# A change to a kernel

A Trainium2 kernel in Tile. Each change is traced through the code before it is run; then its result is given, and at the end why.

## The inputs

From the reference program:

~~~python
D_MODEL = 1024
BATCH = 1
SEQ = 256
DEPTH = 2
DEC_BATCH = 8
DEC_SEQ = 4
PAST_LEN = 2048
PAGE_SIZE = 128
SWA_HEADS = 8
SWA_KV_HEADS = 2
SWA_HEAD_DIM = 64
SWA_WINDOW = 128
ROPE_DIM = SWA_HEAD_DIM // 4
ROPE_THETA = 500000.0
LRU_WIDTH = 512
LRU_BLOCKS = 8
LRU_BLOCK_W = LRU_WIDTH // LRU_BLOCKS
LRU_CONV_W = 4
LRU_C = 8.0
GLA_HEADS = 4
GLA_DK = 64
GLA_DV = 128
GLA_RANK = 16
GLA_TAU = 16.0
GLA_CHUNK = 32
N_MEM = 256
MEM_HEADS = 4
MEM_HEAD_DIM = 128
D_FF = 2816
FFN_CONV_W = 3
EPS = 1e-6
NEG = -1e30
F32 = jnp.float32
SWA_Q = SWA_HEADS * SWA_HEAD_DIM
SWA_KV = SWA_KV_HEADS * SWA_HEAD_DIM
SWA_GROUP = SWA_HEADS // SWA_KV_HEADS
GLA_K = GLA_HEADS * GLA_DK
GLA_V = GLA_HEADS * GLA_DV
MEM_W = MEM_HEADS * MEM_HEAD_DIM
IN_SPLITS = (SWA_Q, SWA_KV, SWA_KV, LRU_WIDTH, LRU_WIDTH, GLA_K, GLA_K, GLA_V, GLA_V, GLA_RANK, D_MODEL, D_MODEL, D_MODEL)
IN_COLS = sum(IN_SPLITS)
kernel_name = 'hybrid_swa_rglru_gla_memxattn_convffn_step'
~~~

The reference program's inputs, by name, type and shape:

~~~text
x_prompt: float32 [1, 256, 1024]
x_sample: float32 [8, 4, 1024]
cache_swa_k: float32 [2, 8, 128, 2, 64]
cache_swa_v: float32 [2, 8, 128, 2, 64]
state_lru_h: float32 [2, 8, 512]
state_lru_conv: float32 [2, 8, 3, 512]
state_gla_s: float32 [2, 8, 4, 64, 128]
cache_mem_k: float32 [2, 8, 256, 4, 128]
cache_mem_v: float32 [2, 8, 256, 4, 128]
state_ffn_conv: float32 [2, 8, 2, 5632]
mem_prompt: float32 [1, 256, 1024]
norm_mix_g: float32 [2, 1024]
w_in: float32 [2, 1024, 6416]
swa_qn_g: float32 [2, 64]
swa_kn_g: float32 [2, 64]
swa_sink: float32 [2, 8]
lru_conv_w: float32 [2, 4, 512]
lru_conv_b: float32 [2, 512]
lru_wa: float32 [2, 8, 64, 64]
lru_ba: float32 [2, 512]
lru_wx: float32 [2, 8, 64, 64]
lru_bx: float32 [2, 512]
lru_lambda: float32 [2, 512]
gla_wa2: float32 [2, 16, 256]
gla_ba: float32 [2, 256]
gla_on_g: float32 [2, 128]
w_branch_a: float32 [2, 512, 1024]
w_branch_b: float32 [2, 512, 1024]
w_branch_c: float32 [2, 512, 1024]
w_out: float32 [2, 1024, 1024]
norm_x_g: float32 [2, 1024]
norm_mem_g: float32 [2, 1024]
x_wq: float32 [2, 1024, 512]
x_wk: float32 [2, 1024, 512]
x_wv: float32 [2, 1024, 512]
x_qn_g: float32 [2, 128]
x_kn_g: float32 [2, 128]
x_wo: float32 [2, 512, 1024]
norm_ffn_g: float32 [2, 1024]
ffn_w_up: float32 [2, 1024, 5632]
ffn_conv_w: float32 [2, 3, 5632]
ffn_conv_b: float32 [2, 5632]
ffn_w_down: float32 [2, 2816, 1024]
~~~

## The kernel

This version passes the check below. Parts that the changes do not touch are left out, as marked.

~~~python
from contextlib import ExitStack
import numpy as np
import concourse.bass as bass
import concourse.tile as tile
from concourse import mybir
from concourse._compat import with_exitstack
F32 = mybir.dt.float32
F32R = mybir.dt.float32r
I32 = mybir.dt.int32
AF = mybir.ActivationFunctionType
ALU = mybir.AluOpType
AX = mybir.AxisListType
P = 128
L = 2
D = 1024
KD = D // P
NP_ = 256
NB = 8
NS = 4
T = NP_ + NB * NS
TB = 96
EPS = 1e-6
NEG = -1e30
I_Q, I_K, I_V, I_XB, I_YB, I_QC, I_KC, I_VC, I_RC, I_G = 0, 4, 5, 6, 10, 14, 16, 18, 22, 26
N_IN = I_G + 24
FT = 22
C_GM, C_GX, C_GF, C_GMEM = 0, 8, 16, 24
C_QN, C_KN, C_SKP, C_SKS = 32, 33, 34, 42
C_LCW, C_LCB, C_LBA, C_LBX, C_LAM = 43, 59, 63, 67, 71
C_GBA, C_GON, C_XQN, C_XKN = 75, 77, 78, 79
C_FCW, C_FCB = 80, 212
C_QNP = 256
N_PRM = 257
FIRST = 5000
AHEAD = 600
RATE = [
    dict(swa=2, gla=2), dict(swa=4, gla=2), dict(swa=4, gla=2), dict(swa=4, gla=2), dict(swa=4, gla=2.5),
    dict(swa=4, gla=3, lru=3), dict(swa=4, gla=3, lru=3), dict(swa=4, gla=3, lru=3),
    dict(gla=3, lru=3), dict(gla=3, lru=4), dict(gla=4), dict(gla=4),
]
_CONST = dict(ident=P, one32=32, two32=32, ones=1, perm=P, sel=4 * P, rc=T, rs=T, m0=P, m1=2 * P, ms=132, mb=2 * NB, gm=P,
              gs=32, rst=T, kb=NB)
N_URGENT = P + 65
_OFF = {}
N_CONST = 0
for _k, _n in _CONST.items():
    _OFF[_k] = N_CONST
    N_CONST += _n
WL = 3 + NP_ + NB * 7
WO = WL - 3
WF = 2 + NP_ + NB * 6
WFO = WF - 2
@with_exitstack
def trunk(ctx: ExitStack, tc: tile.TileContext, a: dict):
    nc = tc.nc
    V, A, PE, G = nc.vector, nc.scalar, nc.tensor, nc.gpsimd
    cp = ctx.enter_context(tc.tile_pool(name="cp", bufs=1))
    wp = ctx.enter_context(tc.tile_pool(name="wp", bufs=4))
    sp = ctx.enter_context(tc.tile_pool(name="sp", bufs=15))
    kp = ctx.enter_context(tc.tile_pool(name="kp", bufs=5))
    gp = ctx.enter_context(tc.tile_pool(name="gp", bufs=8))
    tp = ctx.enter_context(tc.tile_pool(name="tp", bufs=3))
    mp = ctx.enter_context(tc.tile_pool(name="mp", bufs=2, space=bass.MemoryType.PSUM))
    ps_ = ctx.enter_context(tc.tile_pool(name="ps", bufs=4, space=bass.MemoryType.PSUM))
    uid, loads = [0], [0]
    def nm(s):
        uid[0] += 1
        return f"{s}{uid[0]}"
    def s5(dt=F32):
        return sp.tile([P, 4 * WL], dt, tag="s5", name=nm("s5"))
    def s5t(dt=F32):
        return s5(dt)[:, : 4 * T].rearrange("p (k t) -> p k t", t=T)
    def s5v(n, w, dt=F32):
        return s5(dt)[:, : n * w].rearrange("p (k t) -> p k t", t=w)
    def s4(n, w):
        return kp.tile([P, 1024], F32, tag="s4", name=nm("s4"))[:, : n * w].rearrange("p (k t) -> p k t", t=w)
    def sm(shape, tag, bufs=3, dt=F32):
        return tp.tile(shape, dt, tag=tag, bufs=bufs, name=nm(tag))
    def m1(n=T, dt=F32):
        return tp.tile([P, T], dt, tag="m1", bufs=8, name=nm("m1"))[:, :n]
    def g2(w):
        return gp.tile([P, 2, WF], F32, tag="g", name=nm("g")).rearrange("p k t -> p (k t)")[:, :w]
    def psm():
        return ps_.tile([P, 512], F32, tag="sm", name=nm("sm"))
    def pmm():
        return mp.tile([P, 2, 512], F32, tag="mm", name=nm("mm"))
    X = cp.tile([P, KD, T], F32, name="X")
    prm = cp.tile([P, L, N_PRM], F32, name="prm")
    cst = cp.tile([P, N_CONST], F32, name="cst")
    with tc.high_priority(FIRST):
        warm = cp.tile([P, 2], F32, name="warm")
        V.memset(warm, 0.0)
        A.activation(warm[:, 1:2], warm[:, 0:1], AF.Exp)
        nc.sync.dma_start(prm[:, 0, :KD], a["prm"][:, 0, :KD])
        nc.sync.dma_start(X[:, 0:2, :], a["x"][:, 0:2, :])
# ... lines 96 to 101 left out
    nc.sync.dma_start(prm[:, 1], a["prm"][:, 1])
    def cc(k, rows=P):
        return cst[0:rows, _OFF[k] : _OFF[k] + _CONST[k]]
    ident = cc("ident")
    ones = cc("ones")
    xh = cp.tile([P, KD, T], F32R, name="xh")
    xl = cp.tile([P, KD, T], F32R, name="xl")
    sp8 = cp.tile([P, L, 4], F32, name="sp8")
    rm = cp.tile([P, 2], F32, name="rm")
    rmb = cp.tile([P, NP_], F32, name="rmb")
    def weights(src, ahead=AHEAD):
        n = src.shape[1]
        loads[0] += 1
        with tc.high_priority(FIRST * 3 // 4 if loads[0] == 1 else ahead):
            st = wp.tile([P, 1024], F32, tag="wst", bufs=4, name=nm("wst"))
            hi = wp.tile([P, 1024], F32R, tag="whi", bufs=3, name=nm("whi"))
            lo = wp.tile([P, 1024], F32R, tag="wlo", bufs=3, name=nm("wlo"))
            nc.sync.dma_start(st[:, :n], src)
            A.copy(hi[:, :n], st[:, :n])
            V.tensor_sub(lo[:, :n], st[:, :n], hi[:, :n].bitcast(F32))
        return hi, lo
    pace = dict(rates={}, chains={}, credit={})
    def tick():
        for c, n in pace["rates"].items():
            if c in pace["chains"]:
                pace["credit"][c] = pace["credit"].get(c, 0.0) + n / 4
                while pace["credit"][c] >= 1:
                    pace["credit"][c] -= 1
                    pace["chains"][c].step(1)
    def mm3(out, wh, wl, bh, bl, first, last):
        PE.matmul(out, wh, bh, start=first, stop=False)
        PE.matmul(out, wh, bl, start=False, stop=False)
        PE.matmul(out, wl, bh, start=False, stop=last)
    def proj(out, src, nk, bh, bl):
        hi, lo = weights(src)
        for k in range(nk):
            w = slice(k * P, (k + 1) * P)
            mm3(out, hi[:, w], lo[:, w], bh(k), bl(k), k == 0, k == nk - 1)
            if k % 4 == 3:
                tick()
    def split(hi, lo, src):
        A.copy(hi, src)
        V.tensor_sub(lo, src, hi.bitcast(F32))
    def rsqrt(ss, shape, scale):
        n = int(np.prod(shape[1:]))
        def t_(tag):
            t = sm([P, 32], tag)[: shape[0], :n]
            return t if len(shape) == 2 else t.rearrange("p (a b) -> p a b", a=shape[1])
        v, y, t = t_("rv"), t_("ry"), t_("rt")
        V.tensor_scalar(v, ss, scale, EPS, ALU.mult, ALU.add)
        V.tensor_scalar(y.bitcast(I32), v.bitcast(I32), -0.5, 1597463007.0, ALU.mult, ALU.add)
        for _ in range(3):
            V.tensor_mul(t, y, y)
            V.scalar_tensor_tensor(t, t, -0.5, v, ALU.mult, ALU.mult)
            V.scalar_tensor_tensor(y, t, 1.5, y, ALU.add, ALU.mult)
        return y
    def flip(src, n, bw):
        pt = psm()
        for b in range(n):
            PE.transpose(pt[:bw, b * P : (b + 1) * P], src[:, b * bw : (b + 1) * bw], ident)
        return pt[:bw, : n * P].rearrange("p (b j g) -> p b j g", j=4, g=32)
    def norm_prep(l, col):
        pss = psm()
        for k in range(KD):
            g = prm[:, l, col + k : col + k + 1]
            A.activation(xh[:, k, :], X[:, k, :], AF.Copy, scale=g)
            V.scalar_tensor_tensor(xl[:, k, :], X[:, k, :], g, xh[:, k, :].bitcast(F32), ALU.mult, ALU.subtract)
        for k in range(KD):
            sq = m1()
            if loads[0]:
                A.activation(sq, X[:, k, :], AF.Square)
            else:
                G.tensor_mul(sq, X[:, k, :], X[:, k, :])
            q = 32 * (k % 4)
            PE.matmul(pss[q : q + 32, :T], cc("one32"), sq, start=(k < 4), stop=(k >= 4), skip_group_check=True)
        ss = m1()
        A.copy(ss, pss[:, :T])
        pt = flip(ss, 3, TB)
        sr = sm([P, 3], "sr")[:TB]
        V.tensor_reduce(sr, pt[:, :, :, 0], AX.X, ALU.add)
        r = rsqrt(sr, [TB, 3], 1.0 / D)
        pb = psm()
        for b in range(3):
            PE.transpose(pb[:, b * TB : (b + 1) * TB], r[:, b : b + 1].to_broadcast([TB, P]), ident[:TB, :TB])
        rbc = sm([P, T], "rbc", 2)
        A.copy(rbc, pb[:, :T])
        return rbc
    def bc(ap, n):
        return ap.unsqueeze(1).to_broadcast([ap.shape[0], n, ap.shape[1]])
    def head_norm(src, n, ng, scale, nt=T, bw=TB):
        sq = s5()[:, : n * nt].rearrange("p (j t) -> p j t", t=nt)
        A.activation(sq, src, AF.Square)
        pss = psm()
        for j in range(n):
            PE.matmul(pss[32 * j : 32 * j + 32, :nt], cc("one32") if ng == 1 else cc("two32"), sq[:, j], start=True,
                      stop=True, skip_group_check=True)
        yield
        ss = m1(nt)
        A.copy(ss[: 32 * n], pss[: 32 * n, :nt])
        nb = nt // bw
        pt = psm()
        for b in range(nb):
            PE.transpose(pt[:bw, b * P : b * P + 32 * n], ss[: 32 * n, b * bw : (b + 1) * bw], ident[: 32 * n, : 32 * n])
        yield
        cols = pt[:bw, : nb * P].rearrange("p (b j g) -> p b j g", j=4, g=32)[:, :, :n, :ng]
        v = sm([P, 32], "rc")[:bw, : nb * n * ng]
        V.tensor_copy(v.rearrange("p (b j g) -> p b j g", j=n, g=ng), cols)
        r = rsqrt(v, [bw, nb * n * ng], scale)
        yield
        return r
    def spread(r, n, j):
        pb = psm()
        for b in range(3):
            o = b * n + j
            PE.transpose(pb[:, b * TB : (b + 1) * TB], r[:, o : o + 1].to_broadcast([TB, P]), ident[:TB, :TB])
        return pb[:, :T]
    def spread2(r, n):
        pr = psm()
        for b in range(3):
            PE.transpose(pr[: 2 * n, b * TB : (b + 1) * TB], r[:, b * 2 * n : (b + 1) * 2 * n], ident[:TB, :TB])
        rows = m1()[: 2 * n]
        A.copy(rows, pr[: 2 * n, :T])
        def on_rows(j):
            pb = psm()
            PE.matmul(pb[:, :T], cc("sel", 2 * n)[:, j * P : (j + 1) * P], rows, start=True, stop=True)
            return pb[:, :T]
        return on_rows
    def sample(ap):
        return ap.rearrange("p (b s) -> p b s", s=NS)
    def diag(ap):
        return ap.rearrange("p h (b x) -> p h b x", x=36)[:, :, :, :NS]
    def derived():
        lam = prm[:, :, C_LAM : C_LAM + 4]
        e_ = sm([P, L, 4], "sl0", 1)
        d_ = sm([P, L, 4], "sl1", 1)
        q_ = sm([P, L, 4], "sl2", 1)
        A.activation(e_, lam, AF.Abs)
        A.activation(e_, e_, AF.Exp, scale=-1.0)
        V.tensor_scalar(d_, e_, 2.0, None, ALU.add)
        V.reciprocal(d_, d_)
        V.tensor_mul(d_, e_, d_)
        V.tensor_mul(q_, d_, d_)
        V.tensor_scalar(e_, q_, 1.0 / 17.0, None, ALU.mult)
        for n in (15, 13, 11, 9, 7, 5, 3):
            V.scalar_tensor_tensor(e_, e_, 1.0 / n, q_, ALU.add, ALU.mult)
        V.scalar_tensor_tensor(e_, e_, 1.0, d_, ALU.add, ALU.mult)
        V.tensor_scalar(d_, lam, -1.0, 0.0, ALU.mult, ALU.max)
        V.tensor_scalar(e_, e_, -16.0, None, ALU.mult)
        V.scalar_tensor_tensor(sp8, d_, -8.0, e_, ALU.mult, ALU.add)
    def swa(l, Q, KV):
        kf, vf = KV[:, 0, :], KV[:, 1, :]
        pv = psm()
        for b in range(2):
            PE.transpose(pv[:, b * P : (b + 1) * P], vf[:, b * P : (b + 1) * P], ident)
        PE.transpose(pv[:32, 2 * P : 3 * P], vf[:, NP_:T], ident)
        vt = m1(2 * P).rearrange("p (b d) -> p b d", d=P)
        vs = m1(P)[:32]
        A.copy(vt, pv[:, : 2 * P].rearrange("p (b d) -> p b d", d=P))
        A.copy(vs, pv[:32, 2 * P : 3 * P])
        sq = s5t()
        A.activation(sq, Q, AF.Square)
        pq = psm()
        for b in range(2):
            for j in range(4):
                o = b * 8 + j * 2
                PE.matmul(pq[:, o : o + 2], sq[:, j, b * P : (b + 1) * P], cc("two32")[:, :2], start=True, stop=True)
        sblk = m1(2 * P)
        G.memset(sblk, 0.0)
        sb5 = sblk.rearrange("p (b v j s) -> p b v j s", b=NB, v=2, j=4)
        for kv in range(2):
            rows = slice(kv * 64, kv * 64 + 64)
            G.tensor_copy(sb5[rows, :, kv, :, :], sq[rows, :, NP_:T].rearrange("p j (b s) -> p b j s", s=NS))
        for g in range(2):
            PE.matmul(pq[:, 16 + g : 17 + g], sblk[:, g * P : (g + 1) * P], ones, start=True, stop=True)
        rk = yield from head_norm(KV[:, 0:1, :], 1, 2, 1.0 / 64)
        k_rows = spread2(rk, 1)
        rq = rsqrt(pq[:, :18], [P, 18], 1.0 / 64)
        rqs = sm([P, 2], "rqs", 1)
        rqh = sm([P, 2, 2, 4], "rqh", 1)
        V.tensor_scalar(rqh, rq[:, :16].rearrange("p (b j v) -> p b v j", b=2, v=2), 0.125, None, ALU.mult)
        V.tensor_scalar(rqs, rq[:, 16:18], 0.125, None, ALU.mult)
        yield
        qc, qs_ = m1(), m1()
        V.tensor_scalar(qc, cc("rc"), prm[:, l, C_QN : C_QN + 1], None, ALU.mult)
        V.tensor_scalar(qs_, cc("rs"), prm[:, l, C_QNP : C_QNP + 1], None, ALU.mult)
        def rope(x, c, s):
            pr = psm()
            PE.matmul(pr[:, :T], cc("perm"), x, start=True, stop=True)
            t = m1()
            V.tensor_mul(t, pr[:, :T], s)
            V.tensor_mul(x, x, c)
            V.tensor_add(x, x, t)
        V.scalar_tensor_tensor(kf, kf, prm[:, l, C_KN : C_KN + 1], k_rows(0), ALU.mult, ALU.mult)
        rope(kf, cc("rc"), cc("rs"))
        yield
        for j in range(4):
            rope(Q[:, j, :], qc, qs_)
            yield
        oh, ol = s5t(F32R), s5t(F32R)
        for blk in range(2):
            nk = P * (blk + 1)
            qs = slice(blk * P, (blk + 1) * P)
            sink = prm[:, l, C_SKP : C_SKP + 8]
            mask = cc("m1") if blk else cc("m0")
            mx = sm([P, 8], "mx")
            den = sm([P, 8], "den")
            es = sm([P, 8], "es")
            pp = []
            for kv in range(2):
                rows = slice(kv * 64, kv * 64 + 64)
                pt = s5v(4, 2 * P)
                pp.append(pt)
                hb = 2 if blk else 4
                for j0 in range(0, 4, hb):
                    pscore = psm()
# ... lines 317 to 319 left out
                    for j in range(j0, j0 + hb):
                        sc = pscore[:, (j - j0) * nk : (j - j0 + 1) * nk]
                        V.tensor_tensor_reduce(out=pt[:, j, :nk], in0=sc, in1=mask,
                                               scale=rqh[:, blk, kv, j : j + 1], scalar=-3e38, op0=ALU.add,
                                               op1=ALU.max, accum_out=mx[:, kv * 4 + j : kv * 4 + j + 1])
                    yield
            V.tensor_tensor(mx, mx, sink, ALU.max)
            V.tensor_sub(es, sink, mx)
            V.tensor_scalar(mx, mx, -1.0, None, ALU.mult)
            A.activation(es, es, AF.Exp)
            for kv in range(2):
                for j in range(4):
                    h = kv * 4 + j
                    A.activation(pp[kv][:, j, :nk], pp[kv][:, j, :nk], AF.Exp, bias=mx[:, h : h + 1],
                                 accum_out=den[:, h : h + 1])
                yield
            V.tensor_add(den, den, es)
            V.reciprocal(den, den)
            po = psm()
            for kv in range(2):
# ... lines 340 to 343 left out
                ptt = s5v(2, 4 * P)
                for kb in range(blk + 1):
                    ptr = psm()
                    for j in range(4):
                        PE.transpose(ptr[:, j * P : (j + 1) * P], pp[kv][:, j, kb * P : (kb + 1) * P], ident)
                    if kb == 0:
                        A.copy(ptt[:, kb, :], ptr)
                    else:
                        V.tensor_copy(ptt[:, kb, :], ptr)
                    yield
                for kb in range(blk + 1):
                    PE.matmul(po[rows, :], vt[:, kb, rows], ptt[:, kb, :], start=(kb == 0), stop=(kb == blk))
                yield
            pov = po.rearrange("p (j t) -> p j t", t=P)
            A.copy(oh[:, :, qs], pov)
            V.tensor_sub(ol[:, :, qs], pov, oh[:, :, qs].bitcast(F32))
            yield
# ... lines 361 to 363 left out
        nc.sync.dma_start(vc, a["swav"][l])
        qblk = m1(2 * P)
        G.memset(qblk, 0.0)
        qblk = qblk.rearrange("p (b v j s) -> p b v j s", b=NB, v=2, j=4)
# ... lines 368 to 373 left out
        for b in range(NB):
            r = 32 * (b % 4)
            o = 132 * (b // 4)
            PE.matmul(pscore[r : r + 32, o : o + 132], qblk[:, b].rearrange("p v j s -> p (v j s)"), ks[:, b, :],
                      start=True, stop=True)
        pt = m1(264).rearrange("p (g k) -> p g k", k=132)
        mx = sm([P, 8], "mx")[:, :2]
        den = sm([P, 8], "den")[:, :2]
        es = sm([P, 8], "es")[:, :2]
        for g in range(2):
            V.tensor_tensor_reduce(out=pt[:, g, :], in0=pscore[:, g * 132 : g * 132 + 132], in1=cc("ms"),
                                   scale=rqs[:, g : g + 1], scalar=-3e38, op0=ALU.add, op1=ALU.max, accum_out=mx[:, g : g + 1])
        yield
        sink = prm[:, l, C_SKS : C_SKS + 1]
        V.tensor_scalar(mx, mx, sink, -1.0, ALU.max, ALU.mult)
        A.activation(es, mx, AF.Exp, bias=sink)
        for g in range(2):
            A.activation(pt[:, g, :], pt[:, g, :], AF.Exp, bias=mx[:, g : g + 1], accum_out=den[:, g : g + 1])
        yield
        V.tensor_add(den, den, es)
        V.reciprocal(den, den)
        for g in range(2):
            V.tensor_scalar(pt[:, g, :], pt[:, g, :], den[:, g : g + 1], None, ALU.mult)
        pn = sm([P, 2, NB, NS], "pn", 1)
        mb = cc("mb").rearrange("p (g b) -> p g b", b=NB)
        for g in range(2):
            V.tensor_mul(pn[:, g], pt[:, g, P : P + NS].unsqueeze(1).to_broadcast([P, NB, NS]),
                         mb[:, g].unsqueeze(2).to_broadcast([P, NB, NS]))
        ptr = psm()
        for g in range(2):
            PE.transpose(ptr[:, g * P : (g + 1) * P], pt[:, g, :P], ident)
            PE.transpose(ptr[:32, (2 + g) * P : (3 + g) * P], pn[:, g].rearrange("p b s -> p (b s)"), ident)
        yield
        ptt = m1(2 * P)
        ptn = m1(2 * P)[:32]
        A.copy(ptt, ptr[:, : 2 * P])
        V.tensor_copy(ptn, ptr[:32, 2 * P : 4 * P])
        po = psm()
        PE.matmul(po[:, : 2 * P], vs, ptn, start=True, stop=False, skip_group_check=True)
        for b in range(NB):
            PE.matmul(po[:, b * 32 : b * 32 + 32], vc[:, b, :], ptt[:, b * 32 : b * 32 + 32], start=False, stop=True,
                      skip_group_check=True)
        yield
        os = m1(P).rearrange("p (j t) -> p j t", j=4)
        pov = po[:, : 2 * P].rearrange("p (b v j s) -> p v j b s", v=2, j=4, s=NS)
        for kv in range(2):
            rows = slice(kv * 64, kv * 64 + 64)
            A.copy(os[rows].rearrange("p j (b s) -> p j b s", s=NS), pov[rows, kv])
        split(oh[:, :, NP_:T], ol[:, :, NP_:T], os)
        G.dma_start(a["o_kp"][l], kf[:, P:NP_])
# ... lines 424 to 438 left out
        def s5w():
            return s5v(4, WL)[:, :, :WO]
# ... lines 441 to 464 left out
        A.activation(u, u, AF.Sqrt, scale=-1.0)
# ... lines 466 to 472 left out
        hs = hw[:, :, :WO]
# ... lines 474 to 489 left out
    def gla(l, got):
# ... lines 491 to 506 left out
            V.tensor_tensor_scan(cum, cc("rst"), zc[:, t], 0.0, ALU.mult, ALU.add)
# ... lines 508 to 629 left out
        for b in range(0, NB, 2):
            s0 = g2(512).rearrange("p (b h d) -> p b h d", b=2, h=2)
            nc.sync.dma_start(s0, a["glas"][l, :, b : b + 2])
            for i in range(2):
                for h in range(4):
                    PE.matmul(po[32 * h : 32 * h + 32, :P], qg[:, h, 32 * (b + i) : 32 * (b + i) + 32], s0[:, i, h // 2],
                              start=False, stop=(b + i == NB - 1), skip_group_check=True)
            klm = g2(512).rearrange("p (i d) -> p i d", i=2)
            for i in range(2):
                V.tensor_scalar(klm[:, i], kls, cc("kb")[:, b + i : b + i + 1], None, ALU.mult)
            pk = psm()
            for i in range(2):
# ... lines 642 to 645 left out
            for i in range(2):
                for hp in range(2):
                    V.scalar_tensor_tensor(s0[:, i, hp], s0[:, i, hp], elast[:, hp, 8 + b + i : 9 + b + i],
                                           pk[:, (i * 2 + hp) * P : (i * 2 + hp + 1) * P], ALU.mult, ALU.add)
            G.dma_start(a["o_gs"][l, :, b : b + 2], s0)
            yield
        os = m1(P)
        A.copy(os, po[:, :P])
        ptr = psm()
        PE.transpose(ptr[:, :P], os, ident)
        A.copy(o[:, :, NP_:T], ptr[:, :P].rearrange("p (h t) -> p h t", t=32))
        yield
        r = yield from head_norm(o, 4, 1, 1.0 / P)
# ... lines 659 to 670 left out
    def mem_load(l):
        mh = [s5v(4, NP_, F32R), s5v(4, NP_, F32R)]
        ml = [s5v(4, NP_, F32R), s5v(4, NP_, F32R)]
        pss = psm() if l == 0 else None
        for b in range(2):
            with tc.high_priority(AHEAD):
                raw = wp.tile([P, KD, P], F32, tag="wst", bufs=4, name=nm("raw"))
                nc.sync.dma_start(raw, a["mem"][b])
            bs = slice(b * P, (b + 1) * P)
            for k in range(KD):
                g = prm[:, l, C_GMEM + k : C_GMEM + k + 1]
                hi = mh[k // 4][:, k % 4, bs]
                A.activation(hi, raw[:, k], AF.Copy, scale=g)
                V.scalar_tensor_tensor(ml[k // 4][:, k % 4, bs], raw[:, k], g, hi.bitcast(F32), ALU.mult, ALU.subtract)
            if l == 0:
                sq = s5v(KD, P)
                A.activation(sq, raw, AF.Square)
                for k in range(KD):
                    q = 32 * (k % 4)
                    PE.matmul(pss[q : q + 32, bs], cc("one32"), sq[:, k], start=(k < 4 and b == 0), stop=(k >= 4),
                              skip_group_check=True)
        if l == 0:
            ss = m1(NP_)
            A.copy(ss, pss[:, :NP_])
            pt = flip(ss, 2, P)
            sr = sm([P, 3], "sr")[:, :2]
            V.tensor_reduce(sr, pt[:, :, :, 0], AX.X, ALU.add)
            V.tensor_copy(rm, rsqrt(sr, [P, 2], 1.0 / D))
            pb = psm()
            for b in range(2):
                PE.transpose(pb[:, b * P : (b + 1) * P], rm[:, b : b + 1].to_broadcast([P, P]), ident)
            A.copy(rmb, pb[:, :NP_])
        return mh, ml
    def mem_k(l, mh, ml):
        km = s5v(4, NP_)
        for h in (0, 2):
            pm = pmm()
            for i in range(2):
                proj(pm[:, i, :NP_], a["wk"][l, h + i], KD, lambda k: mh[k // 4][:, k % 4], lambda k: ml[k // 4][:, k % 4])
            with tc.high_priority(AHEAD):
                V.tensor_mul(km[:, h : h + 2], pm[:, :, :NP_], bc(rmb, 2))
        return km
    def mem_k_norm(l, km):
        r = run(head_norm(km, 4, 1, 1.0 / P, NP_, P))
        for h in (0, 2):
            pb = psm()
            for i in range(2):
                for b in range(2):
                    PE.transpose(pb[:, i * NP_ + b * P : i * NP_ + b * P + P],
                                 r[:, b * 4 + h + i : b * 4 + h + i + 1].to_broadcast([P, P]), ident)
            V.scalar_tensor_tensor(km[:, h : h + 2], km[:, h : h + 2], prm[:, l, C_XKN : C_XKN + 1],
                                   pb.rearrange("p (h t) -> p h t", t=NP_), ALU.mult, ALU.mult)
        G.dma_start(a["o_mk"][l], km)
# ... lines 724 to 742 left out
                k0, nk_all = 0, sum(nks)
                for src, nk in zip(srcs(m + i), nks):
                    hi, lo = weights(src)
                    for k in range(nk):
                        todo.append((i, k0 + k, hi[:, k * P : (k + 1) * P], lo[:, k * P : (k + 1) * P]))
                    k0 += nk
            if m == 0 and nk_all == KD:
                todo.sort(key=lambda t: t[1] // 4)
            for i, k, hi, lo in todo:
                mm3(pm[:, i, :T], hi, lo, bh(k), bl(k), k == 0, k == nk_all - 1)
            with tc.high_priority(AHEAD):
                V.tensor_add(X[:, m : m + 2], X[:, m : m + 2], pm[:, :, :T])
            if out is not None:
                nc.sync.dma_start(out[:, m : m + 2], X[:, m : m + 2])
    def load_kc(l, b):
        kc = s4(4, NP_) if b < 5 else s5v(4, NP_)
        nc.sync.dma_start(kc, a["mk"][l, b])
        return kc
    def load_vc(l, b, new):
        if new is g2:
            vc = [g2(512), g2(512)]
        else:
            t = s4(2, 512)
            vc = [t[:, 0], t[:, 1]]
        for m in range(2):
            nc.sync.dma_start(vc[m], a["mv"][l, b, :, m])
        return vc
    def cross(l, mh, ml, kcs, vcs):
        rbc = norm_prep(l, C_GX)
        km = mem_k(l, mh, ml)
        mem_k_norm(l, km)
        Q, sq, qp = s5t(), s5t(), s5t()
        G.memset(qp, 0.0)
        sqs = m1(P)
        for h in (0, 2):
            pm = pmm()
            for i in range(2):
                proj(pm[:, i, :T], a["wq"][l, h + i], KD, lambda k: xh[:, k, :], lambda k: xl[:, k, :])
            hs = slice(h, h + 2)
            with tc.high_priority(AHEAD):
                V.tensor_mul(Q[:, hs], pm[:, :, :T], bc(rbc, 2))
            A.activation(sq[:, hs], Q[:, hs], AF.Square)
            A.activation(Q[:, hs], Q[:, hs], AF.Copy, scale=prm[:, l, C_XQN : C_XQN + 1])
            G.tensor_copy(sqs.rearrange("p (h t) -> p h t", h=4)[:, hs], sq[:, hs, NP_:T])
            G.tensor_copy(diag(qp)[:, hs], Q[:, hs, NP_:T].rearrange("p h (b s) -> p h b s", s=NS))
        pq = psm()
        for b in range(2):
            for h in range(4):
                PE.matmul(pq[:, b * 4 + h : b * 4 + h + 1], sq[:, h, b * P : (b + 1) * P], ones, start=True, stop=True)
        PE.matmul(pq[:, 8:9], sqs, ones, start=True, stop=True)
        A.activation(warm[:, 1:2], sq[:, 3, :1], AF.Exp, scale=0.0)
        r = rsqrt(pq[:, :9], [P, 9], 1.0 / P)
        rq = sm([P, 9], "rq9", 1)
        V.tensor_scalar(rq, r, P ** -0.5, None, ALU.mult)
        vm = s5v(2, 512)
        mem_v(l, 0, vm, psm(), mh, ml)
        pst, pmv = psm(), psm()
        for b in range(NB):
            for h in range(4):
                PE.matmul(pst[32 * h : 32 * h + 32, :NP_], qp[:, h, 32 * b : 32 * b + 32], kcs[b][:, h], start=(b == 0),
                          stop=(b == NB - 1), skip_group_check=True)
        vcs = vcs + [load_vc(l, b, s4) for b in range(4, NB)]
        ptt = [s5v(4, NP_), s5v(4, NP_)]
        pts, nmx, den = [], [], []
        def scores(b):
            ts = slice(b * P, (b + 1) * P)
            pt = s5v(4, NP_)
            mx = sm([P, 8], "mx")[:, :4]
            dn = sm([P, 8], "den")[:, :4]
            pts.append(pt)
            den.append(dn)
            pm = pmm()
            for h in range(4):
                PE.matmul(pm[:, h // 2, (h % 2) * NP_ : (h % 2 + 1) * NP_], Q[:, h, ts], km[:, h], start=True, stop=True)
            ps3 = pm.rearrange("p i (h t) -> p (i h) t", t=NP_)
            f = rq[:, 4 * b : 4 * b + 4]
            for h in (0, 2):
                V.tensor_reduce(mx[:, h : h + 2], ps3[:, h : h + 2], AX.X, ALU.max, negate=True)
            V.tensor_mul(mx, mx, f)
            for h in range(4):
                A.activation(pt[:, h], ps3[:, h], AF.Exp, bias=mx[:, h : h + 1], scale=f[:, h : h + 1],
                             accum_out=dn[:, h : h + 1])
        def flips(b):
            ts = slice(b * P, (b + 1) * P)
            pt, dn = pts[b], den[b]
            V.reciprocal(dn, dn)
            for h in range(4):
                V.tensor_scalar(pt[:, h], pt[:, h], dn[:, h : h + 1], None, ALU.mult)
            for m in range(2):
                ptr = psm()
                for h in range(4):
                    PE.transpose(ptr[:, h * P : (h + 1) * P], pt[:, h, m * P : (m + 1) * P], ident)
                dst = ptt[m][:, :, ts]
                src = ptr.rearrange("p (h t) -> p h t", t=P)
                if m:
                    V.tensor_copy(dst, src)
                else:
                    A.copy(dst, src)
        pss = m1(2 * P)
        mx1 = sm([P, 8], "mx")[:, :1]
        dn1 = sm([P, 8], "den")[:, :1]
        V.tensor_reduce(mx1, pst[:, :NP_], AX.X, ALU.max, negate=True)
        V.tensor_mul(mx1, mx1, rq[:, 8:9])
        A.activation(pss, pst[:, :NP_], AF.Exp, bias=mx1, scale=rq[:, 8:9], accum_out=dn1)
        scores(0)
        V.reciprocal(dn1, dn1)
        V.tensor_scalar(pss, pss, dn1, None, ALU.mult)
        scores(1)
        ptr = psm()
        pp = [s5t(), s5t()]
        for m in range(2):
            G.memset(pp[m], 0.0)
            PE.transpose(ptr[:, m * P : (m + 1) * P], pss[:, m * P : (m + 1) * P], ident)
        for m in range(2):
            V.tensor_copy(diag(pp[m]), ptr[:, m * P : (m + 1) * P].rearrange("p (h b s) -> p h b s", b=NB, s=NS))
# ... lines 858 to 863 left out
        for b in range(NB):
            vcb = vcs[b]
            for m in range(2):
                for h in range(4):
                    PE.matmul(po[32 * h : 32 * h + 32, :P], pp[m][:, h, 32 * b : 32 * b + 32],
                              vcb[m][:, h * P : (h + 1) * P], start=(b == 0 and m == 0), stop=(b == NB - 1 and m == 1),
                              skip_group_check=True)
        os = m1(P)
        A.copy(os, po[:, :P])
        ptr = psm()
        PE.transpose(ptr[:, :P], os, ident)
# ... lines 875 to 883 left out
        for m in range(0, KD, 2):
            hi, lo = weights(a["wo"][l, m // 2], 0 if m == 2 else AHEAD)
            pm = pmm()
            for i in range(2):
# ... lines 888 to 892 left out
    def ffn(l):
        rbc = norm_prep(l, C_GF)
        fhist = s5()[:, : 4 * FT * NB].rearrange("p (f b s) -> p f b s", b=NB, s=2)
        fout = s5()[:, : 2 * FT * (2 + 2 * NB)].rearrange("p (f b) -> p f b", b=2 + 2 * NB)
        nc.sync.dma_start(fhist, a["fconv"][l])
        hh = [s5t(F32R) for _ in range(6)]
        hl = [s5t(F32R) for _ in range(6)]
        for c in range(FT):
# ... lines 901 to 903 left out
            u = gp.tile([P, 2, WF], F32, tag="g", name=nm("u"))
# ... lines 905 to 913 left out
            y = gp.tile([P, 2, WF], F32, tag="g", name=nm("y"))
            for i in range(2):
                f = 2 * c + i
                w = [prm[:, l, C_FCW + f * 3 + j : C_FCW + f * 3 + j + 1] for j in range(3)]
                A.activation(y[:, i, :WFO], u[:, i, 2:], AF.Identity, scale=w[2], bias=prm[:, l, C_FCB + f : C_FCB + f + 1])
                for j in (1, 0):
                    V.scalar_tensor_tensor(y[:, i, :WFO], u[:, i, j : j + WFO], w[j], y[:, i, :WFO], ALU.mult, ALU.add)
            A.activation(y[:, 0, :WFO], y[:, 0, :WFO], AF.Silu)
            h = m1()
            ys = y[:, :, 2 + NP_ :].rearrange("p k (b s) -> p k b s", s=6)
            G.tensor_mul(h[:, :NP_], y[:, 0, :NP_], y[:, 1, :NP_])
# ... lines 925 to 927 left out
        residual(lambda m: [a["down"][l, m][:, : 8 * P], a["down"][l, m][:, 8 * P : 16 * P], a["down"][l, m][:, 16 * P :]],
                 (8, 8, 6), lambda k: hh[k // 4][:, k % 4], lambda k: hl[k // 4][:, k % 4],
                 a["o_x"] if l == L - 1 else None)
    def run(gen):
        while True:
            try:
                next(gen)
            except StopIteration as e:
                return e.value
    class Chain:
        def __init__(self, gen):
            self.gen, self.out, self.done = gen, None, False
        def step(self, n):
            for _ in range(n):
                if self.done:
                    return
                try:
                    next(self.gen)
                except StopIteration as e:
                    self.out, self.done = e.value, True
        def finish(self):
            while not self.done:
                self.step(1)
            return self.out
    def mixers(l):
        rbc = norm_prep(l, C_GM)
        chains, got = {}, {}
        def win(i, n):
            pm = pmm()
            for j in range(n):
                proj(pm[:, j, :T], a["win"][l, i + j], KD, lambda k: xh[:, k, :], lambda k: xl[:, k, :])
            return pm
        def plain(i, n, dst):
            pm = win(i, n)
            with tc.high_priority(AHEAD):
                V.tensor_mul(dst, pm[:, :n, :T], bc(rbc, n))
        pace["chains"] = chains
        pace["credit"] = {}
        def rate(i):
            pace["rates"] = RATE[i]
        Q, KV = s5t(), s5t()
# ... lines 969 to 974 left out
        pm = psm()
        wac = m1(2 * P).rearrange("p (k m) -> p k m", k=KD)
        nc.sync.dma_start(wac, a["wac"][l])
        V.tensor_mul(wac, wac, prm[:, l, C_GM : C_GM + KD].unsqueeze(2).to_broadcast([P, KD, 32]))
        for k in range(KD):
            q = 32 * (k % 4)
            PE.matmul(pm[q : q + 32, :T], wac[:, k], X[:, k, :], start=(k < 4), stop=(k >= 4), skip_group_check=True)
        ac = m1()
        V.tensor_mul(ac, pm[:, :T], rbc)
        got["ac"] = ac
# ... lines 985 to 999 left out
        rate(4)
        hist = sm([P, 4, NB, 3], "lhist", 1)
        nc.sync.dma_start(hist, a["lconv"][l])
        xb = s5().rearrange("p (k t) -> p k t", t=WL)
        xbs = xb[:, :, 3 + NP_ :].rearrange("p k (b s) -> p k b s", s=7)
        G.memset(xb[:, :, 0:3], 0.0)
# ... lines 1006 to 1024 left out
        def gate(x, r):
            rate(r)
            for m in range(0, KD, 2):
                pm = win(I_G + (m // 2) * 6 + x * 2, 2)
                g = gp.tile([P, 2, WF], F32, tag="g", name=nm("g"))[:, :, :T]
                with tc.high_priority(AHEAD):
                    V.tensor_mul(g, pm[:, :, :T], bc(rbc, 2))
                A.activation(g, g, AF.Sigmoid)
                gates[x, m] = g
        bh = [s5t(F32R), s5t(F32R)]
        bl = [s5t(F32R), s5t(F32R)]
        def branch(x, r):
            oh, ol = chains[("swa", "lru", "gla")[x]].finish()
            rate(r)
            for m in range(0, KD, 2):
# ... lines 1040 to 1049 left out
                if x:
                    V.tensor_add(acc[m], acc[m], g)
                else:
                    acc[m] = g
                if x == 2:
# ... lines 1055 to 1064 left out
        kcs = [load_kc(l, b) for b in range(NB)]
        vcs = [load_vc(l, b, g2) for b in range(4)]
        residual(lambda m: [a["wout"][l, m]], (KD,), lambda k: bh[k // 4][:, k % 4], lambda k: bl[k // 4][:, k % 4])
        return mh, ml, kcs, vcs
# ... lines 1069 to 1071 left out
_OUTS = dict(
# ... lines 1073 to 1076 left out
def _constants():
    c = np.zeros((P, N_CONST), np.float32)
    def put(k, x):
        x = np.asarray(x, np.float32)
        c[: x.shape[0], _OFF[k] : _OFF[k] + _CONST[k]] = x
    inv = np.float32(500000.0) ** (-np.arange(8, dtype=np.float32) * np.float32(2.0) / np.float32(16))
    pos = np.concatenate([np.arange(NP_), np.tile(2048 + np.arange(NS), NB)]).astype(np.float32)
    ang = (inv[:, None].astype(np.float32) * pos[None, :]).astype(np.float32)
    rc, rs = np.ones((P, T)), np.zeros((P, T))
    pm = np.zeros((P, P))
    for v in (0, 64):
        rc[v : v + 8], rc[v + 8 : v + 16] = np.cos(ang), np.cos(ang)
        rs[v : v + 8], rs[v + 8 : v + 16] = -np.sin(ang), np.sin(ang)
        for d in range(8):
            pm[v + d + 8, v + d] = 1
            pm[v + d, v + d + 8] = 1
    put("rc", rc)
    put("rs", rs)
    put("perm", pm)
    put("ident", np.eye(P))
    b2 = np.zeros((P, 32))
    b2[:64, 0] = 1
    b2[64:, 1] = 1
    put("two32", b2)
    put("one32", np.ones((P, 32)))
    put("ones", np.ones((P, 1)))
    i, j = np.arange(P)[:, None], np.arange(2 * P)[None, :]
    put("m0", np.where(j[:, :P] <= i, 0.0, NEG))
    rel = i + P - j
    put("m1", np.where((rel >= 0) & (rel <= P), 0.0, NEG))
    s, j = (np.arange(P) % NS)[:, None], np.arange(132)[None, :]
    rel = s + P - j
    put("ms", np.where((rel >= 0) & (rel <= P), 0.0, NEG))
    p = np.arange(P)[:, None, None]
    b, g = np.arange(NB)[None, None, :], np.arange(2)[None, :, None]
    put("mb", (b == g * 4 + p // 32).reshape(P, 2 * NB))
    s, t = np.arange(P)[:, None], np.arange(P)[None, :]
    put("gm", (s // 32 == t // 32) & (s <= t))
    s, t = s[:32], t[:, :32]
    put("gs", (s // 4 == t // 4) & (s <= t))
    rst = np.ones((1, T))
    rst[0, 0:NP_:32] = 0
    rst[0, NP_:T:NS] = 0
    put("rst", np.repeat(rst, P, 0))
    put("kb", np.arange(32)[:, None] // NS == np.arange(NB)[None, :])
    r, cidx = np.arange(8)[:, None, None], np.arange(P)[None, None, :]
    put("sel", (r == 2 * np.arange(4)[None, :, None] + cidx // 64).reshape(8, 4 * P))
    return c
def _tiles(w, ck):
    l, k, n = w.shape
    return w.reshape(l, k // P, P, n // ck, ck).transpose(0, 3, 2, 1, 4).reshape(l, n // ck, P, k // P * ck)
def _cols(x):
    return x.reshape(L, -1, P).transpose(2, 0, 1)
def _lay(i):
    d = {}
    x = np.concatenate([i["x_prompt"].reshape(NP_, D), i["x_sample"].reshape(NB * NS, D)], 0)
    d["x"] = x.reshape(T, KD, P).transpose(2, 1, 0)
    d["mem"] = i["mem_prompt"].reshape(2, P, KD, P).transpose(0, 3, 2, 1)
    d["cst"] = _constants()
    prm = np.zeros((P, L, N_PRM), np.float32)
    def put(c, x):
        prm[:, :, c : c + x.shape[2]] = x
    put(C_GM, _cols(i["norm_mix_g"]))
    put(C_GX, _cols(i["norm_x_g"]))
    put(C_GF, _cols(i["norm_ffn_g"]))
    put(C_GMEM, _cols(i["norm_mem_g"]))
    put(C_QN, _cols(np.tile(i["swa_qn_g"], (1, 2))))
    qp = i["swa_qn_g"]
    put(C_QNP, _cols(np.tile(np.concatenate([qp[:, 8:16], qp[:, :8], qp[:, 16:]], 1), (1, 2))))
    put(C_KN, _cols(np.tile(i["swa_kn_g"], (1, 2))))
    put(C_SKP, np.tile(i["swa_sink"][None], (P, 1, 1)))
    put(C_SKS, np.tile(np.repeat(i["swa_sink"], NS, axis=1), (1, 4)).T[:, :, None])
    put(C_LCW, i["lru_conv_w"].reshape(L, 4, 4, P).transpose(3, 0, 2, 1).reshape(P, L, 16))
    put(C_LCB, _cols(i["lru_conv_b"]))
    put(C_LBA, _cols(i["lru_ba"]))
    put(C_LBX, _cols(i["lru_bx"]))
    put(C_LAM, _cols(i["lru_lambda"]))
    put(C_GBA, _cols(i["gla_ba"]))
# ... lines 1155 to 1162 left out
    cut = np.cumsum([512, 128, 128, 512, 512, 256, 256, 512, 512, 16, D, D])
    q, k, v, xb, yb, qc, kc, vc, rc, ac, ga, gb, gc = np.split(w, cut, axis=2)
    def perm(z, axis):
        s = z.shape
        z = z.reshape(s[:axis] + (2, 4, 64) + s[axis + 1 :])
        return np.swapaxes(z, axis, axis + 1).reshape(s)
    ac = np.concatenate([ac, np.zeros((L, D, 16), np.float32)], axis=2)
    d["wac"] = _tiles(ac, 32).reshape(L, P, KD, 32)
    gates = np.stack([g.reshape(L, D, 4, 2 * P) for g in (ga, gb, gc)], axis=3).reshape(L, D, 3 * D)
    w = np.concatenate([perm(q, 2), k, v, xb, yb, qc, kc, vc, rc, gates], axis=2)
    d["win"] = _tiles(w, P)
    br = np.stack([_tiles(z, 256) for z in (perm(i["w_branch_a"], 1), i["w_branch_b"], i["w_branch_c"])], 1)
# ... lines 1175 to 1201 left out
def _unlay(r):
    x = r["o_x"].transpose(2, 1, 0).reshape(T, D)
    yp, ys = x[:NP_].reshape(1, NP_, D), x[NP_:].reshape(NB, NS, D)
    kp = r["o_kp"].transpose(0, 2, 1).reshape(L, 1, P, 2, 64)
# ... lines 1206 to 1212 left out
    gp = r["o_gp"].transpose(0, 2, 1, 3).reshape(L, 1, 4, 64, P)
    gs = r["o_gs"].transpose(0, 2, 3, 1, 4).reshape(L, NB, 4, 64, P)
    mk = r["o_mk"].transpose(0, 3, 2, 1).reshape(L, 1, NP_, 4, P)
    mv = r["o_mv"].transpose(0, 2, 1, 3).reshape(L, 1, NP_, 4, P)
    fc = r["o_fc"].reshape(L, P, FT, 2, 2 + 2 * NB).transpose(0, 4, 3, 2, 1).reshape(L, 2 + 2 * NB, 2 * FT * P)
    fp, fs = fc[:, None, :2], fc[:, 2:].reshape(L, NB, 2, 2 * FT * P)
    out = (yp, ys, kp, vp, lhp, lcp, gp, mk, mv, fp, ks, vs, lhs, lcs, gs, fs)
    return tuple(np.ascontiguousarray(z) for z in out)
def kernel(**inputs):
# ... lines 1222 to 1226 left out
    for k, v in arrays.items():
        aps[k] = nc.dram_tensor(f"in_{k}", v.shape, mybir.dt.from_np(v.dtype), kind="ExternalInput").ap()
    for k, s in _OUTS.items():
        aps[k] = nc.dram_tensor(k, s, F32, kind="ExternalOutput").ap()
# ... lines 1231 to 1235 left out
~~~

## The check

Each version is built for the chip and then run in the instruction-level simulator with its race detector on. The run must end, and the outputs must be finite and agree with the reference within bounds. A version can fail by a data race, a semaphore race, a deadlock, NaN or inf, wrong values, a read of memory that it has not written, or a refusal by the build. The simulator fills memory that was never written with NaN and refuses most reads of bytes that still belong to an earlier tile. Tile gives a tile its slot at its first write; tiles of one tag take their slots in the order in which the code first writes them, while other ready work may be reordered; a deadlock over slots is found when the kernel is built. The race detector takes semaphore waits and drains, with what follows from them, as order. Queue order serves between TensorE's matmuls and transposes, except in the row-tile case below; on another engine it does not order a compute instruction's write after an earlier compute instruction's read, whatever the distance. It also counts as data races, when nothing orders them, two engines on one PSUM bank and 32-partition quadrant, reads included; two matmuls from different row tiles of one tiling mode into one bank and quadrant; and two Pool instructions in which different Q7 cores both read or both write the same 16 partitions, the cores being counted from each operand's start partition. A wait on an engine's compute instruction covers its earlier compute instructions. Most reads of SBUF or PSUM bytes last written under another tensor's name are refused, padding included.

## Change 1, to the kernel above

~~~diff
--- before.py
+++ after.py
@@ -39,7 +39,7 @@
     dict(gla=3, lru=3), dict(gla=3, lru=4), dict(gla=4), dict(gla=4),
 ]
 _CONST = dict(ident=P, one32=32, two32=32, ones=1, perm=P, sel=4 * P, rc=T, rs=T, m0=P, m1=2 * P, ms=132, mb=2 * NB, gm=P,
-              gs=32, rst=T, kb=NB)
+              gs=32, rst=T, kb=NB, dg=32)
 N_URGENT = P + 65
 _OFF = {}
 N_CONST = 0
@@ -166,14 +166,11 @@
             g = prm[:, l, col + k : col + k + 1]
             A.activation(xh[:, k, :], X[:, k, :], AF.Copy, scale=g)
             V.scalar_tensor_tensor(xl[:, k, :], X[:, k, :], g, xh[:, k, :].bitcast(F32), ALU.mult, ALU.subtract)
-        for k in range(KD):
-            sq = m1()
-            if loads[0]:
-                A.activation(sq, X[:, k, :], AF.Square)
-            else:
-                G.tensor_mul(sq, X[:, k, :], X[:, k, :])
-            q = 32 * (k % 4)
-            PE.matmul(pss[q : q + 32, :T], cc("one32"), sq, start=(k < 4), stop=(k >= 4), skip_group_check=True)
+        for k in range(0, KD, 2):
+            sq = g2(2 * T)
+            A.activation(sq, X[:, k : k + 2, :], AF.Square)
+            G.tensor_add(sq[:, :T], sq[:, :T], sq[:, T:])
+            PE.matmul(pss[16 * k : 16 * k + 32, :T], cc("one32"), sq[:, :T], start=True, stop=True, skip_group_check=True)
         ss = m1()
         A.copy(ss, pss[:, :T])
         pt = flip(ss, 3, TB)
@@ -261,21 +258,26 @@
         sq = s5t()
         A.activation(sq, Q, AF.Square)
         pq = psm()
-        for b in range(2):
-            for j in range(4):
-                o = b * 8 + j * 2
-                PE.matmul(pq[:, o : o + 2], sq[:, j, b * P : (b + 1) * P], cc("two32")[:, :2], start=True, stop=True)
+        for j in range(4):
+            PE.matmul(pq[32 * j : 32 * j + 32, :NP_], cc("two32"), sq[:, j, :NP_], start=True, stop=True, skip_group_check=True)
+        ss = m1(NP_)
+        A.copy(ss, pq[:, :NP_])
         sblk = m1(2 * P)
         G.memset(sblk, 0.0)
         sb5 = sblk.rearrange("p (b v j s) -> p b v j s", b=NB, v=2, j=4)
         for kv in range(2):
             rows = slice(kv * 64, kv * 64 + 64)
             G.tensor_copy(sb5[rows, :, kv, :, :], sq[rows, :, NP_:T].rearrange("p j (b s) -> p b j s", s=NS))
+        pq = flip(ss, 2, P)
+        pg = psm()
+        rv = sm([P, 32], "rc")[:, :18]
+        V.tensor_copy(rv[:, :16].rearrange("p (b j v) -> p b j v", b=2, j=4), pq[:, :, :, :2])
         for g in range(2):
-            PE.matmul(pq[:, 16 + g : 17 + g], sblk[:, g * P : (g + 1) * P], ones, start=True, stop=True)
+            PE.matmul(pg[:, g : 1 + g], sblk[:, g * P : (g + 1) * P], ones, start=True, stop=True)
+        V.tensor_copy(rv[:, 16:18], pg[:, :2])
         rk = yield from head_norm(KV[:, 0:1, :], 1, 2, 1.0 / 64)
         k_rows = spread2(rk, 1)
-        rq = rsqrt(pq[:, :18], [P, 18], 1.0 / 64)
+        rq = rsqrt(rv, [P, 18], 1.0 / 64)
         rqs = sm([P, 2], "rqs", 1)
         rqh = sm([P, 2, 2, 4], "rqh", 1)
         V.tensor_scalar(rqh, rq[:, :16].rearrange("p (b j v) -> p b v j", b=2, v=2), 0.125, None, ALU.mult)
@@ -773,7 +775,6 @@
         mem_k_norm(l, km)
         Q, sq, qp = s5t(), s5t(), s5t()
         G.memset(qp, 0.0)
-        sqs = m1(P)
         for h in (0, 2):
             pm = pmm()
             for i in range(2):
@@ -783,15 +784,19 @@
                 V.tensor_mul(Q[:, hs], pm[:, :, :T], bc(rbc, 2))
             A.activation(sq[:, hs], Q[:, hs], AF.Square)
             A.activation(Q[:, hs], Q[:, hs], AF.Copy, scale=prm[:, l, C_XQN : C_XQN + 1])
-            G.tensor_copy(sqs.rearrange("p (h t) -> p h t", h=4)[:, hs], sq[:, hs, NP_:T])
             G.tensor_copy(diag(qp)[:, hs], Q[:, hs, NP_:T].rearrange("p h (b s) -> p h b s", s=NS))
-        pq = psm()
-        for b in range(2):
-            for h in range(4):
-                PE.matmul(pq[:, b * 4 + h : b * 4 + h + 1], sq[:, h, b * P : (b + 1) * P], ones, start=True, stop=True)
-        PE.matmul(pq[:, 8:9], sqs, ones, start=True, stop=True)
-        A.activation(warm[:, 1:2], sq[:, 3, :1], AF.Exp, scale=0.0)
-        r = rsqrt(pq[:, :9], [P, 9], 1.0 / P)
+        pss = psm()
+        for h in range(4):
+            PE.matmul(pss[32 * h : 32 * h + 32, :T], cc("one32"), sq[:, h], start=True, stop=True, skip_group_check=True)
+        ss, sqs = m1(), sm([P, 32], "rv")
+        A.copy(ss, pss[:, :T])
+        A.activation(warm[:, 1:2], ss[:, :1], AF.Exp, scale=0.0)
+        v = sm([P, 32], "rc")[:, :9]
+        pt = flip(ss, 2, P)
+        V.tensor_copy(v[:, :8].rearrange("p (b j) -> p b j", b=2), pt[:, :, :, 0])
+        V.tensor_tensor_reduce(out=sqs, in0=ss[:, NP_:T], in1=cc("dg"), scale=1.0, scalar=0.0, op0=ALU.mult, op1=ALU.add,
+                               accum_out=v[:, 8:9])
+        r = rsqrt(v, [P, 9], 1.0 / P)
         rq = sm([P, 9], "rq9", 1)
         V.tensor_scalar(rq, r, P ** -0.5, None, ALU.mult)
         vm = s5v(2, 512)
@@ -1118,6 +1123,7 @@
     rst[0, 0:NP_:32] = 0
     rst[0, NP_:T:NS] = 0
     put("rst", np.repeat(rst, P, 0))
+    put("dg", np.arange(P)[:, None] % 32 == np.arange(32)[None, :])
     put("kb", np.arange(32)[:, None] // NS == np.arange(NB)[None, :])
     r, cidx = np.arange(8)[:, None, None], np.arange(P)[None, None, :]
     put("sel", (r == 2 * np.arange(4)[None, :, None] + cidx // 64).reshape(8, 4 * P))
~~~

### Trace

1. The hunks, in order.
- `_CONST` gains `dg=32` as its last key. `N_CONST` grows by 32 columns, 128 bytes per partition of `cst`.
- `norm_prep`: eight `m1` squares become four `g2(2 * T)` tiles (pool `gp`, tag "g"). ScalarE squares two k-slices, Pool adds the halves, and TensorE does one matmul per pair into `pss[16 * k : 16 * k + 32, :T]`.
- `swa`: the query sums go through row-form matmuls, `ss = m1(NP_)`, `flip`, a second bank `pg`, and an "rc" tile `rv` of 18 columns.
- `cross`: `sqs = m1(P)` and its Pool copy go. The sums become four matmuls into `pss`, a copy to `ss`, `flip`, and a `tensor_tensor_reduce` against `cc("dg")`, with `sqs` now from tag "rv" and `v` from tag "rc".
- `_constants`: `put("dg", ...)`.

2. Constants. Offsets accumulate in dictionary order. `dg` comes last, so no earlier offset moves, and `N_URGENT` = 128 + 65 = 193 still covers `ident`, `one32`, `two32` and `ones` (128 + 32 + 32 + 1). The put broadcasts [128,1] against [1,32] to [128,32], which fills all its rows. The DMA that loads the rest of `cst` is in the omitted lines 96 to 101, so its bounds are not judged.

3. `norm_prep` arithmetic. WF = 2 + 256 + 48 = 306, so a "g" tile has 612 columns and 2T = 576 fits. `sq[:, :T]` and `sq[:, T:]` are both 288 wide. For k = 0, 2, 4, 6 the output rows start at 0, 32, 64, 96: one quadrant each. Each matmul is its own group with `start=True`; the Trainium skill's PSUM page says the clear covers the bank on the quadrants written, so the groups do not touch one another's bits. All 128 rows of `pss` are written before `A.copy(ss, pss[:, :T])`. After `flip`, the reduce over j adds four quadrant sums of two slices each, which is all eight. The values are right.

4. Pool operand legality there: `G.tensor_add` has SBUF operands only, all starting at partition 0, so each Q7 core stays on its own 16 partitions. ScalarE writes `sq` first, and Tile makes the semaphores. The activation's output is [128,576] against an input of [128,2,288]; the element counts agree and both are contiguous. Whether the builder asks for equal shapes is not shown by the printed lines, so nothing is rested on it.

5. Slots of tag "g". The pool is `gp = ... bufs=8`, and `norm_prep` did not use it before. Question: who holds "g" slots when each `norm_prep` runs? There are three callers: `mixers`, `cross` and `ffn`.
In `mixers`, before returning: `vcs = [load_vc(l, b, g2) for b in range(4)]`. With `new is g2`, `load_vc` runs `vc = [g2(512), g2(512)]` and then `nc.sync.dma_start(vc[m], ...)` for m = 0, 1. For b = 0: two tiles. b = 1: four in all. b = 3: eight. All eight are first written by these DMAs, and eight is the whole tag.

6. When do those eight come free? `mixers` returns `vcs`, and `cross(l, mh, ml, kcs, vcs)` takes it as a parameter, so `cross` follows in code order. The readers of `vcs[0..3]` are in the loop `for b in range(NB): vcb = vcs[b]`, in `PE.matmul(po[...], pp[m][:, h, ...], vcb[m][...])`. `vcs = vcs + [load_vc(l, b, s4) ...]` keeps the first four entries as the "g" tiles. The first release, of vcs[0][0], needs the b = 0, m = 0 matmuls to be done.

7. What do those matmuls need? Backwards: `pp[m]` is filled from `ptr`, a transpose of `pss`; that `pss` is an Exp of `pst`; `pst` is the matmul of `qp` with `kcs`; `qp` is copied from `Q`; and `Q` is written by `V.tensor_mul(Q[:, hs], pm[:, :, :T], bc(rbc, 2))`. `rbc` is what `norm_prep(l, C_GX)` returns, the first line of `cross`.

8. And `rbc` needs, inside `norm_prep`: `pb` from `r`, from `sr`, from `ss`, from `pss`, from the matmul that reads `sq[:, :T]`. For k = 0, `sq = g2(2 * T)` is the ninth "g" tile after the eight of `vcs`. Its first write, the Square, needs a slot. First writes of one tag go in code order, so it cannot be placed ahead of the `vcs` loads, and raised priority does not alter that.
So the chain closes: the Square for k = 0 waits for a release of vcs[0][0] or another of the eight; each release waits for matmuls that need `rbc`; `rbc` waits for that Square. No schedule gets past it.
The old code drew `sq` from `m1`, tag "m1" with 8 buffers, which `vcs` does not occupy.

9. Could an earlier "g" tile be the one released? Any earlier user (such as `gla`'s `s0` and `klm`, the gates) precedes the `vcs` loads, so all eight of those must already have been granted before `sq`'s turn. The eight live tiles are then exactly `vcs`. The omitted lines 858 to 863 stand just before the printed loop and cannot remove its reads of `vcs`.

10. `swa`, briefly. `pq[32*j : 32*j+32, :NP_]` fills four quadrants for j = 0..3, and `flip(ss, 2, P)` gives [128,2,4,32]; columns g = 0, 1 are the two heads of `two32`. The copy into (b j v) has the old order b*8 + j*2 + v. `pg` columns 0 and 1 go to `rv[:, 16:18]`, so all 18 are written before `rsqrt`. `rv` stays live over `head_norm`, which takes another "rc" tile out of three. Sound in values.

11. `cross` sums, briefly. `v[:, :8]` has index b*4 + h, as `f = rq[:, 4*b : 4*b+4]` expects. Row p of `ss` holds head p // 32, and the `dg` mask takes token p % 32 of the 32 sampled ones: the (h t) order of the removed `sqs`. The reduce reads SBUF only. Its accumulator writes `v[:, 8:9]` before `rsqrt` reads it. No fault in the values.

12. Weighing. Data order, PSUM banks and values show nothing wrong in the rewritten sums. The slot cycle of steps 5 to 8 holds on every schedule, in layer 0's `cross` already, and is met when the kernel is built, before any simulation. The forecast is a deadlock over the eight "g" slots: `norm_prep`'s new tile in `cross` against the preloaded `vcs`.

Verdict before the run: it deadlocks (chance of passing: 3 in 100).

### Result

The version deadlocked.

~~~text
DeadlockException: Deadlock detected!
Tile s4567_3813 (needed by I-3814, InstDMACopy from kernel.py::770) is waiting for a slot of tag 's4' of pool 'kp' (bufs=5); all of that tag's slots are held by s4449_3043, s4450_3045, s4451_3047, s4452_3049, s4453_3051.
Tile g494_3340 (needed by I-3341, InstActivation from kernel.py::171) is waiting for a slot of tag 'g' of pool 'gp' (bufs=8); all of that tag's slots are held by g457_3059, g458_3060, g459_3063, g460_3064, g461_3067, g462_3068, g463_3071, g464_3072.
Tile whi591_3881 (needed by I-3884, InstTensorCopy from kernel.py::120) is waiting for a slot of tag 'whi' of pool 'wp' (bufs=3); all of that tag's slots are held by whi560_3718, whi563_3724, whi588_3875.
Tile wst616_4154 (needed by I-4157, InstDMACopy from kernel.py::119) is waiting for a slot of tag 'wst' of pool 'wp' (bufs=4); all of that tag's slots are held by wst590_3880, wst604_4058, wst608_4090, wst612_4122.
If the tiles on a line above must be live at the same time, raise bufs= for their tag or give some of them another tag.
  line 1237, in kernel: with tile.TileContext(nc) as tc:
~~~

## Trying a fix

Steps 5 to 8 found it. `g494_3340`, wanted by the `InstActivation` at line 171, is the Square's ninth tile; `g457_3059` to `g464_3072` are the eight preloaded `vcs`. The `s4` line shows the same cross-attention standstill. The square needs a slot that is free or comes free without waiting for `rbc`.

~~~diff
--- before.py
+++ after.py
@@ -168,8 +168,8 @@
             V.scalar_tensor_tensor(xl[:, k, :], X[:, k, :], g, xh[:, k, :].bitcast(F32), ALU.mult, ALU.subtract)
         for k in range(0, KD, 2):
-            sq = g2(2 * T)
+            sq = s5v(2, T)
             A.activation(sq, X[:, k : k + 2, :], AF.Square)
-            G.tensor_add(sq[:, :T], sq[:, :T], sq[:, T:])
-            PE.matmul(pss[16 * k : 16 * k + 32, :T], cc("one32"), sq[:, :T], start=True, stop=True, skip_group_check=True)
+            G.tensor_add(sq[:, 0], sq[:, 0], sq[:, 1])
+            PE.matmul(pss[16 * k : 16 * k + 32, :T], cc("one32"), sq[:, 0], start=True, stop=True, skip_group_check=True)
         ss = m1()
         A.copy(ss, pss[:, :T])
~~~

Tag `s5` has 15 slots of 1260 columns. On entry to `cross`, `mh` and `ml` hold four and `kcs[5]` to `kcs[7]` three; `bh` and `bl` are released by the preceding residual, so a square finds a slot and leaves it after its matmul. Pool sizes do not change, and the output shape now equals the input's. The left-out lines, the longer-lived `rc` tile in `swa` and the loading of `dg` remain as risks, but small ones. Chance of passing: 87 in 100.

The patched version passed the check.

The run confirms that the parts of the change that the patch keeps pass the check; the patched version was not run on a chip. The patch cures the fault and keeps the paired squares, the Pool adds and the four matmuls. It gives up only the tag: the squares now share "s5" with longer-lived tiles. "The Square's ninth tile" is wrong: it is the ninth "g" tile counted from the `vcs` loads, and the first square of that `norm_prep`.

## Why change 1 failed

The deciding rule, from the account of Tile under "The check", is that a tile takes its slot at its first write, in code order within a tag; a slot wanted by a tile on which all the holders' readers depend is never released. Before the change the squares drew from `m1()`, a tag that the preloaded `vcs` does not hold, so `rbc` could be computed while all eight "g" slots were full.

On a chip. The build stops while the instructions are being ordered, so no program exists and nothing reaches a chip.

The trace in hindsight. The forecast was right, and steps 5 to 8 decided it. Step 9's conclusion that the holders are "exactly `vcs`" fits eight names with closely spaced numbers.

Step 2 left the constant load's bounds open because those lines are omitted; the patched version passes with `dg` in place. Step 4 left open whether a flat [128,576] output against a [128,2,288] input is accepted. The failing build got as far as ordering that activation, so it was not refused when written; the patched version gives both sides one shape, so its pass does not show how the simulator takes the flat form. The rewritten sums judged sound in steps 10 and 11 also stand in the patched version. The trace did not follow the other tags in the message.

To carry over. When a scratch tile is moved to another tag, count that tag's slots held at every call site of the helper, preloaded tiles included, and check that enough of its slots come free without waiting for the helper's own result.
